# Two-layer trunk of gated attention and convolution with RMS normalisation

A Trainium2 kernel in Tile, and a series of changes to it. Each change is traced through the code, then its result is given.

The kernel runs two layers over 256 tokens of width 1024, kept as two 128-row tiles `xs`. Input and output projection weights stream on the SP queue into six `raw` slots, are split into a high and a low float32r part by ScalarE and VectorE, and TensorE sums three products per weight tile in PSUM. Each layer normalises and transposes `xs`, projects it, runs the forgetting, compressed and two softmax attention branches and the convolution, gates them, and adds the output projection back to `xs`. SP, TensorE and GpSimd follow code order, as do VectorE and ScalarE in the layer-0 prologue; elsewhere those two may be reordered. Semaphores generated from the recorded reads and writes of each tile order the engines, and each tag shares a fixed number of slots.

## The inputs

The reference program's inputs, by name, type and shape:

~~~text
x: float32 [1, 256, 1024]
norm_g: float32 [2, 1024]
w_in: float32 [2, 1024, 3612]
fox_b: float32 [2, 4]
conv_w: float32 [2, 31, 256]
conv_b: float32 [2, 256]
conv_ln_g: float32 [2, 256]
conv_ln_b: float32 [2, 256]
conv_pw: float32 [2, 256, 256]
cmp_pe_k: float32 [2, 32, 64]
cmp_pe_v: float32 [2, 32, 64]
cmp_k_w1: float32 [2, 2048, 256]
cmp_k_w2: float32 [2, 256, 64]
cmp_v_w1: float32 [2, 2048, 256]
cmp_v_w2: float32 [2, 256, 64]
w_out: float32 [2, 1024, 1024]
final_g: float32 [1024]
~~~

## The kernel

This version passes the check below. Parts that the changes do not touch are left out, as marked.

~~~python
import math
from contextlib import ExitStack, nullcontext
import numpy as np
import concourse.bass as bass
import concourse.tile as tile
from concourse import mybir
from concourse._compat import with_exitstack
F32 = mybir.dt.float32
F32R = mybir.dt.float32r
AF = mybir.ActivationFunctionType
ALU = mybir.AluOpType
AX = mybir.AxisListType
PS = bass.MemoryType.PSUM
L, T, DM = 2, 256, 1024
YW = 288
RAW, HILO = 6, 8
AHEAD = 4
WARM = 5, 3
LAG = 1
EPS = 1e-6
NEG = -1e30
GELU_C = math.sqrt(2.0 / math.pi)
FQ, FK, FV, FF, FG, GLU, CG = 0, 256, 512, 768, 772, 1028, 1540
NQ, NKC, NVC, NKS, NVS, NKW, NVW, NGL, NGT = 1796, 2308, 2436, 2564, 2692, 2820, 2948, 3076, 3100
HEAD_PERM = np.concatenate(
    [np.r_[j * 64:(j + 1) * 64, (4 + j) * 64:(5 + j) * 64] for j in range(4)])
def _r(a, n):
    return np.arange(a, a + n)
S_COLS = np.concatenate([
# ... lines 30 to 35 left out
NS = len(S_COLS) // 128
A_COLS = np.concatenate([_r(NVS, 128), _r(NVW, 128), _r(NGL, 24)])
B_COLS = np.concatenate([_r(FV, 256), _r(FF, 4)])
NA, NB = len(A_COLS), len(B_COLS)
O_ROWS = np.concatenate([_r(0, 512), 512 + HEAD_PERM])
SM = {}
_o = 0
for _n, _w in (("cw", 64), ("cb", 2), ("lg", 2), ("lb", 2), ("pek", 32), ("pev", 32), ("fb", 4)):
    SM[_n] = (_o, _w)
    _o += _w
SM_N = _o
W2 = {"w2k": (0, 128), "w2v": (128, 128), "pw": (256, 512)}
W2_N = 768
CF = {}
_o = 0
for _n, _w in (("gc", 8), ("id", 128), ("ck", 256), ("sk", 256),
               ("cc", 16), ("sc", 16), ("s4", 32), ("sh", 32), ("vm", 8), ("val", 2), ("fx", 6), ("mk", 384), ("cm", 32), ("hm", 4)):
    CF[_n] = (_o, _w)
    _o += _w
CF_N = _o
CF0 = 136
def _consts():
    c = np.zeros((128, CF_N), np.float32)
    def put(n, a):
        o, w = CF[n]
        c[:, o:o + w] = a
    p = np.arange(128)
    put("id", np.eye(128))
    tri = np.zeros((128, 2, 256))
    for t in range(2):
        tri[:, t, :] = (p[:, None] + 128 * t) <= np.arange(256)[None, :]
    inv = (np.float32(500000.0) ** (-np.arange(0, 16, 2, dtype=np.float32) / np.float32(16))).astype(np.float32)
    d = p % 64
    def tables(pos):
        ang = pos.astype(np.float32)[None, :] * inv[d % 8][:, None]
        rot = (d < 16)[:, None]
        cos = np.where(rot, np.cos(ang.astype(np.float64)), 1.0)
        sin = np.where(rot, np.sin(ang.astype(np.float64)), 0.0) * np.where(d < 8, -1.0, 1.0)[:, None]
        return cos.astype(np.float32), sin.astype(np.float32)
    cos, sin = tables(np.arange(256))
    put("ck", cos)
    put("sk", sin)
    cos, sin = tables(np.arange(16) * 16 + 31)
    put("cc", cos * np.float32(0.5))
    put("sc", sin * np.float32(0.5))
    put("s4", np.tile(np.eye(32), (4, 1)))
    put("sh", np.tile(0.5 * np.eye(32), (4, 1)))
    vm = np.zeros((128, 4, 2))
    for g in range(2):
        for j in range(4):
            vm[g * 64 + j * 16:g * 64 + j * 16 + 16, j, g] = 0.5
    put("vm", vm.reshape(128, 8))
    put("val", np.stack([p >= 31, np.ones(128)], 1))
    i = p % 32
    put("fx", np.stack([i == 0, i == 1, (i == 2) | (i == 3), (i == 0) | (i == 1),
                        -1.0 * (i == 2), -1.0 * (i == 3)], 1))
    q = p[:, None]
    diag = np.where(q >= p[None, :], 0.0, NEG)
    put("mk", np.concatenate([diag, np.zeros((128, 128)), diag], 1))
    put("hm", (p[:, None] // 32) == np.arange(4)[None, :])
    n = np.arange(16)[None, :]
    put("cm", np.concatenate([np.where((16 * n + 31 <= q + 128 * t) & (n < 15), 0.0, NEG) for t in range(2)], 1))
    return c, tri.reshape(128, 512)
SWAP8 = list(range(8, 16)) + list(range(0, 8)) + list(range(16, 32))
@with_exitstack
def trunk(ctx, tc, a, out, dbg=None):
    nc = tc.nc
    ve, sc, gp, te = nc.vector, nc.scalar, nc.gpsimd, nc.tensor
    cp = ctx.enter_context(tc.tile_pool(name="cp", bufs=1))
    wp = ctx.enter_context(tc.tile_pool(name="wp", bufs=1))
    pp = ctx.enter_context(tc.tile_pool(name="pp", bufs=1, space=PS))
    dp = ctx.enter_context(tc.tile_pool(name="dp", bufs=1, space=bass.MemoryType.DRAM))
    E = mybir.EngineType
    ctx.enter_context(tc.manual_schedule(engines={E.SP, E.PE, E.Pool}))
    def psum(tag, bufs, nm):
        return pp.tile([128, 512], F32, name=nm, tag=tag, bufs=bufs)
    def pz(nm):
        return psum("z", 2, nm)
    def pscore(nm):
        return psum("s", 3, nm)
    def ppt(nm):
        return psum("pt", 2, nm)
    def po(nm):
        return psum("o", 1, nm)
    KS = ((0, 3), (3, 3), (6, 2))
    cf = cp.tile([128, CF_N], F32, name="cf")
    xs = [cp.tile([128, DM], F32, name=f"x{t}", tag="x", bufs=2) for t in range(2)]
    sms = [None] * L
    def C(n, i=None):
        o, w = CF[n]
        return cf[:, o:o + w] if i is None else cf[:, o + i:o + i + 1]
    def load_x(t):
        nc.sync.dma_start(xs[t], a["x"][t * 128:(t + 1) * 128])
    def load_sm(l):
        sms[l] = cp.tile([128, SM_N], F32, name=f"sm_{l}", tag="sm", bufs=2)
        nc.sync.dma_start(sms[l], a["sm"][l])
    S_ORDER = (2, 3, 4, 5, 12, 13, 14, 15, 6, 7, 8, 9, 0, 1, 10, 11, "w1", 16, 17, 18, 19, 20, 21, 22, 23)
    queue = []
    parts = []
    for l in range(L):
        for i, (nw, n1) in enumerate((("A", NA),) * 3 + (("B", NB),) * 3):
            k, n = KS[i % 3]
            queue.append(((nw, i % 3, l), a["w" + nw][l, :, k * n1:(k + n) * n1], n * n1))
            parts.append(((nw, i % 3, l), n * n1))
        queue.append(lambda l=l: load_sm(l))
        for i in S_ORDER:
            if i == "w1":
                for m in range(2):
                    for q in range(4):
                        queue.append((("w1", m, q, l), a["w1"][l, m, q], 1024))
                continue
            queue.append((("S", i, l), a["wS"][l, i], 1024))
            parts.append((("S", i, l), 1024))
            if i == 3:
                if l == 0:
                    queue.append(lambda: nc.sync.dma_start(cf[:, CF0:], a["cf"][:, CF0:]))
                queue.append((("tri", l), a["tri"], 512))
        for i in range(8):
            queue.append((("O", i, l), a["wo"][l, i // 4, i % 4], 1024))
            parts.append((("O", i, l), 1024))
    raws, split, held = {}, {}, [0]
    marks = [{}]
    def mark():
        at = {}
        for i in reversed(nc.cur_bb.bb.instructions):
            if i.engine in (E.DVE, E.Activation) and i.engine not in at and i.name not in formed:
                at[i.engine] = i
            if len(at) == 2:
                break
        marks.append(at)
    formed = set()
    def behind(engine, made):
# ... lines 168 to 171 left out
    def pump():
        while queue and (callable(queue[0]) or held[0] < RAW):
            q = queue.pop(0)
            if callable(q):
                q()
                continue
            key, src, n = q
            w = wp.tile([128, 1024], F32, name="w" + "_".join(map(str, key)), tag="raw", bufs=RAW)
            nc.sync.dma_start(w[:, :n], src)
            raws[key] = w[:, :n]
            held[0] += 1
    def used(n):
        held[0] -= n
        pump()
    def split_hi():
        key, n = parts.pop(0)
        nm = "w" + "_".join(map(str, key))
        w = raws.pop(key)
        hi = wp.tile([128, 1024], F32R, name=nm + "h", tag="hi", bufs=HILO)[:, :n]
        lo = wp.tile([128, 1024], F32R, name=nm + "l", tag="lo", bufs=HILO)[:, :n]
        behind(E.Activation, lambda: sc.copy(hi, w))
        split[key] = hi, lo
        def low():
            behind(E.DVE, lambda: ve.tensor_tensor(lo, w, hi.bitcast(F32), op=ALU.subtract))
            used(1)
        return low
    def split_next():
        if not parts or parts[0][0] not in raws:
            return False
        split_hi()()
        return True
    def need(key, ahead=AHEAD):
        while key not in split:
            assert split_next(), key
        n = sum(1 for k in split)
        while n < ahead + 1 and split_next():
            n += 1
        return split[key]
    load_x(0)
    load_x(1)
    gB = []
    def load_g(src, nm):
        g = cp.tile([128, DM], F32, name=nm, tag="gB", bufs=1)
        nc.sync.dma_start(g, bass.AP(tensor=src.tensor, offset=src.offset, ap=[[0, 128], [1, DM]]))
        gB.append(g)
    idle = cp.tile([128, 1], F32R, name="idle", tag="mx", bufs=4)
    ve.memset(idle.bitcast(F32), 1.0)
    nc.scalar.dma_start(cf[:, 0:CF0], a["cf"][:, 0:CF0])
    pump()
    def turn(n):
        p = po("turn")
        for i in range(n):
            te.matmul(p, idle.broadcast_to([128, 128]), idle.broadcast_to([128, 512]), start=True, stop=True)
    turn(WARM[0])
    g0p = [pscore(f"g0p{i}") for i in range(2)]
    for i in range(8):
        te.transpose(g0p[i // 4][:, i % 4 * 128:(i % 4 + 1) * 128], C("gc", i).broadcast_to([128, 128]), C("id"))
    turn(WARM[1])
    gB.append(None)
    ybuf = [[dp.tile([128, YW], F32, name=f"ybuf{l}{i}") for i in range(2)] for l in range(L)]
    hTh = cp.tile([128, 8, 256], F32R, name="hTh")
    hTl = cp.tile([128, 8, 256], F32R, name="hTl")
    mixh, mixl = hTh, hTl
    mhalf = cp.tile([128, 2], F32, name="mhalf")
    gp.memset(mhalf, -0.5)
    klz = [cp.tile([128, 512], F32R, name=f"klz{g}") for g in range(2)]
    kcx = [cp.tile([128, 32], F32R, name=f"kcx{g}") for g in range(2)]
    for g in range(2):
        gp.memset(klz[g][(1 - g) * 64:(2 - g) * 64].bitcast(F32), 0.0)
        gp.memset(kcx[g][(1 - g) * 64:(2 - g) * 64].bitcast(F32), 0.0)
    halves = [(slice(g * 64, (g + 1) * 64), slice((1 - g) * 64, (2 - g) * 64)) for g in range(2)]
    class Norm:
        def __init__(self, l):
            self.l = l
            self.ms = cp.tile([128, 6], F32, name=f"ms_{l}", tag="ms", bufs=2)
            self.rs = cp.tile([128, 2], F32, name=f"rs_{l}", tag="rs", bufs=2)
            self.hs = {}
        def squares(self, t, engines="sv"):
            if t not in self.hs:
                self.hs[t] = cp.tile([128, DM], F32, name=f"h{t}_{self.l}", tag="P", bufs=3)
            for i, e in enumerate(engines):
                c = slice(i * 512, (i + 1) * 512)
                h, x, ms = self.hs[t][:, c], xs[t][:, c], self.ms[:, 3 * t + i:3 * t + i + 1]
                if e == "s":
                    sc.activation(h, x, AF.Square, scale=1.0 / 32.0, accum_out=ms)
                elif e == "v":
                    ve.scalar_tensor_tensor(h, x, 1.0 / 1024.0, x, op0=ALU.mult, op1=ALU.mult, accum_out=ms)
        def rms(self, t):
            ms, r = self.ms[:, 3 * t:3 * t + 3], self.rs[:, t:t + 1]
            ve.tensor_scalar(r, ms[:, 0:1], ms[:, 1:2], EPS, op0=ALU.add, op1=ALU.add)
            gp.tensor_tensor(r, r, mhalf[:, 0:1], op=ALU.pow)
        def scale(self, t):
            h, r = self.hs[t], self.rs[:, t:t + 1]
            for i, c in enumerate((slice(0, 512), slice(512, 1024))):
                g = gB[self.l][:, c] if self.l else g0p[i]
                ve.scalar_tensor_tensor(h[:, c], xs[t][:, c], r, g, op0=ALU.mult, op1=ALU.mult)
            return h
        def norm(self, t):
            self.squares(t, "ss" if t else "sv")
            self.rms(t)
            return self.scale(t)
        def trans_hi(self, t, banks):
            h = self.hs.pop(t)
            self.ps = getattr(self, "ps", {})
            for k4 in range(2):
                p = banks[k4](f"hp{t}{k4}_{self.l}")
                for i in range(4):
                    k = k4 * 4 + i
                    te.transpose(p[:, i * 128:(i + 1) * 128], h[:, k * 128:(k + 1) * 128], C("id"))
                pv = self.ps[t, k4] = p.rearrange("p (k c) -> p k c", k=4)
                sc.copy(hTh[:, k4 * 4:k4 * 4 + 4, t * 128:(t + 1) * 128], pv)
# ... lines 283 to 290 left out
    def store(t, h):
        for c in (slice(0, 512), slice(512, 1024)):
            nc.sync.dma_start(out[t * 128:(t + 1) * 128, c], h[:, c])
    def last_norm(t, cols, fin):
        ms, r, g, x = fin.ms, fin.rs[:, t:t + 1], gB[L], xs[t]
        c0, n = cols.start, cols.stop - cols.start
        if c0 == 0:
            fin.h = cp.tile([128, DM], F32, name="hlast", tag="P", bufs=3)
        h = fin.h[:, cols]
        if cols.stop < DM:
            i = 3 + (c0 > 0)
            sc.activation(h, x[:, cols], AF.Square, scale=1.0 / 32.0, accum_out=ms[:, i:i + 1])
# ... lines 303 to 308 left out
        ve.tensor_tensor(r, ms[:, 3:4], ms[:, 5:6], op=ALU.add)
        gp.tensor_tensor(r, r, mhalf[:, 0:1], op=ALU.pow)
        ve.tensor_tensor(h, x[:, cols], g[:, cols], op=ALU.mult)
        sc.mul(fin.h[:, 0:512], fin.h[:, 0:512], r)
        ve.tensor_scalar(fin.h[:, 512:], fin.h[:, 512:], r, None, op0=ALU.mult)
        store(t, fin.h)
    cur = Norm(0)
    for l in range(L):
        def nm(s):
            return f"{s}_{l}"
# ... lines 319 to 325 left out
        vsw = cp.tile([128, 2, 256], F32, name=nm("vsw"), tag="vsw", bufs=1)
        fv = cp.tile([128, 2, 256], F32, name=nm("fv"), tag="fv", bufs=1)
        gl = cp.tile([128, 2, 24], F32, name=nm("gl"), tag="gl", bufs=1)
        ff = cp.tile([128, 2, 4], F32, name=nm("ff"), tag="ff", bufs=1)
# ... lines 330 to 353 left out
        def s(i, ahead=AHEAD):
            mark()
            hi, lo = need(("S", i, l), ahead)
            if i % 2 == 0:
                bank[i // 2] = pz(nm(f"ps{i}"))
            o = bank[i // 2][:, (i % 2) * 256:(i % 2 + 1) * 256]
            hi = hi.rearrange("p (k c) -> p k c", k=8)
            lo = lo.rearrange("p (k c) -> p k c", k=8)
            for k in range(8):
                te.matmul(o, hi[:, k], hTh[:, k], start=k == 0, stop=False)
                te.matmul(o, hi[:, k], hTl[:, k], start=False, stop=False)
                te.matmul(o, lo[:, k], hTh[:, k], start=False, stop=k == 7)
            del split["S", i, l]
        def s2(i):
            return bank.pop(i // 2).rearrange("p (i t) -> p i t", i=2)
        def rope(src, cos, sin, shape, name):
            r = cp.tile([128, 512], F32, name=nm(name + "r"), tag="rr", bufs=2)
            u = cp.tile([128, 512], F32, name=nm(name + "u"), tag="ru", bufs=2)
# ... lines 372 to 381 left out
            return uv
        def masked(o, x, m, mx):
            ve.tensor_tensor_reduce(o, x, m, -1.0, 3.0e38, ALU.add, ALU.min, mx)
        def scaled(x, r):
            ve.tensor_scalar(x, x, r, None, op0=ALU.mult)
        sgt = [None]
        def gates(i):
            p = s2(16 + 2 * i)
            u = cp.tile([128, 2, 256], F32, name=nm(f"tg{i}"), tag="tg", bufs=1)
            sc.activation(u, p, AF.Tanh, scale=0.5)
            ve.scalar_tensor_tensor(sgt[0][:, 2 * i:2 * i + 2], u, 1.0, p, op0=ALU.add, op1=ALU.mult)
        def mixed(c0, n, src, scale, cols=slice(0, 256)):
            m = sgt[0][:, c0:c0 + n, cols]
            ve.scalar_tensor_tensor(m, m, scale, src, op0=ALU.mult, op1=ALU.mult)
# ... lines 396 to 400 left out
        yc = cp.tile([128, 2, 256], F32, name=nm("yc"), tag="yc", bufs=1)
        ypad = cp.tile([128, 2, YW], F32, name=nm("ypad"), tag="xp", bufs=2)
        gp.memset(ypad[:, :, 0:30], 0.0)
        gp.memset(ypad[:, :, 286:], 0.0)
        pconv = {}
        def glu(i):
            p = s2(2 + 2 * i)
            th = cp.tile([128, 512], F32, name=nm(f"th{i}"), tag="tg", bufs=1)[:, 0:256]
            sc.activation(th, p[:, 1], AF.Tanh, scale=0.5)
            ve.scalar_tensor_tensor(ypad[:, i, 30:286], th, 1.0, p[:, 0], op0=ALU.add, op1=ALU.mult)
            y = ybuf[l][i]
            gp.dma_start(y, ypad[:, i])
            yr = cp.tile([128, 4, 284], F32, name=nm(f"yr{i}"), tag="yr", bufs=2)
            for j in range(4):
                gp.dma_start(yr[j * 32:(j + 1) * 32], bass.AP(
                    tensor=y.tensor, offset=y.offset + j, ap=[[YW, 32], [32 * YW, 4], [1, 284]]))
            pconv[i] = yr
        def taps(i):
            if i == 0:
                sgt[0] = cp.tile([128, 2, 32, 32], F32, name=nm("cw"), tag="sg", bufs=1)
            cw = sgt[0][:, i]
            behind(E.DVE, lambda: ve.tensor_tensor(
                cw, C("sh").unsqueeze(1).broadcast_to([128, 32, 32]),
                S("cw")[:, i * 32:(i + 1) * 32].unsqueeze(2).broadcast_to([128, 32, 32]), op=ALU.mult))
            pconv[i] = pconv[i], cw.rearrange("p (g q) c -> p g q c", g=4)
        def conv():
            p = pscore(nm("pcn"))
            for i in range(2):
                yr, w = pconv[i]
                for q in range(8):
                    for g in range(4):
                        te.matmul(p[g * 32:(g + 1) * 32, i * 256:(i + 1) * 256], w[:, g, q], yr[:, g, 4 * q:4 * q + 256],
                                  start=q == 0, stop=q == 7)
            sgt[0] = cp.tile([128, 8, 256], F32, name=nm("sg"), tag="sg", bufs=1)
            for i in range(2):
                sc.activation(yc[:, i], p[:, i * 256:(i + 1) * 256], AF.Identity, bias=S("cb")[:, i:i + 1])
        ln = {}
        def ln_stats():
            pt = ln["p"] = ppt(nm("lnp"))
            st = cp.tile([128, 2, 6], F32, name=nm("st"), tag="st", bufs=1)
            mv = ln["mv"] = cp.tile([128, 2, 2], F32, name=nm("mv"), tag="mv", bufs=1)
            rv = ln["rv"] = cp.tile([128, 2], F32, name=nm("rv"), tag="rv", bufs=1)
            for t in range(2):
                for c in range(2):
                    o = t * 256 + c * 128
                    te.transpose(pt[:, o:o + 128], yc[:, c, t * 128:(t + 1) * 128], C("id"))
            for t in range(2):
                ve.bn_stats(st[:, t], pt[:, t * 256:(t + 1) * 256])
                ve.bn_aggr(mv[:, t], st[:, t])
            ve.tensor_scalar(rv, mv[:, :, 1], EPS, None, op0=ALU.add)
            gp.tensor_tensor(rv, rv, mhalf[:, :2], op=ALU.pow)
            yn = ln["yn"] = cp.tile([128, 2, 256], F32, name=nm("yn"), tag="rr", bufs=2)
            for t in range(2):
                ve.tensor_scalar(yn[:, t], pt[:, t * 256:(t + 1) * 256], mv[:, t, 0:1], rv[:, t:t + 1],
                                 op0=ALU.subtract, op1=ALU.mult)
        def ln_swish():
            yn = ln["yn"]
            pn = ppt(nm("lnq"))
            for t in range(2):
                for c in range(2):
                    te.transpose(pn[:, c * 256 + t * 128:c * 256 + t * 128 + 128], yn[:, t, c * 128:(c + 1) * 128],
                                 C("id"))
            yl = cp.tile([128, 2, 256], F32, name=nm("yl"), tag="rr", bufs=2)
            yt = ln["yt"] = cp.tile([128, 2, 256], F32, name=nm("yt"), tag="ru", bufs=2)
            for c in range(2):
                sc.activation(yl[:, c], pn[:, c * 256:(c + 1) * 256], AF.Identity, bias=S("lb")[:, c:c + 1],
                              scale=S("lg")[:, c:c + 1])
            sc.activation(yt, yl, AF.Tanh, scale=0.5)
            ve.scalar_tensor_tensor(yt, yt, 1.0, yl, op0=ALU.add, op1=ALU.mult)
# ... lines 470 to 478 left out
        gate = cp.tile([128, 2, 8, 3], F32, name=nm("gate"), tag="gate", bufs=1)
        fa = cp.tile([128, 8], F32, name=nm("fa"), tag="fa", bufs=1)
        fe = cp.tile([128, 8], F32, name=nm("fe"), tag="fe", bufs=1)
        ls = cp.tile([128, 8], F32, name=nm("ls"), tag="ls", bufs=1)
# ... lines 483 to 488 left out
        def forget():
            ffv = ff.rearrange("p t h -> p (t h)")
            lsr = cp.tile([128, 512], F32R, name=nm("lsr"), tag="ru", bufs=2)
# ... lines 492 to 501 left out
        def triangle():
            fx["tri"] = cp.tile([128, 512], F32R, name=nm("tri"), tag="PT", bufs=4)
            sc.copy(fx["tri"], raws.pop(("tri", l)))
            used(1)
        def cumulate():
# ... lines 507 to 511 left out
            cc = cp.tile([128, 512], F32, name=nm("cc"), tag="rr", bufs=2)
# ... lines 513 to 516 left out
        def bias_rows():
            ch, cl = fx["cc"]
            cLR = cp.tile([128, 512], F32R, name=nm("cLR"), tag="vbd", bufs=1)
            cL, cR = cLR[:, 0:256], cLR[:, 256:512]
            ct = cp.tile([128, 512], F32, name=nm("ct"), tag="ru", bufs=2)
# ... lines 522 to 526 left out
            cLh = [cp.tile([128, 2, 256], F32R, name=nm(f"cLh{i}"), tag=f"kh{i}", bufs=1) for i in range(2)]
# ... lines 528 to 530 left out
        def fox_q():
            fq = fx["q"] = cp.tile([128, 2, 2, 256], F32R, name=nm("fq"), tag="P", bufs=3)
# ... lines 533 to 537 left out
        def fox_k0():
            fx["k"] = cp.tile([128, 2, 2, 256], F32R, name=nm("fk"), tag="P", bufs=3)
            fx["kl"] = [cp.tile([128, 2, 256], F32R, name=nm(f"fklz{g}"), tag="xp", bufs=2) for g in range(2)]
# ... lines 541 to 559 left out
        BR = ((0, slice(0, 128)), (1, slice(128, 384)))
        def fox_exp(h):
            i, g = h // 2, h % 2
            if g == 0:
                fP[i] = cp.tile([128, 2, 384], F32, name=nm(f"fP{i}"), tag="P", bufs=3)
                fmx[i] = cp.tile([128, 4], F32, name=nm(f"fmx{i}"), tag="mx", bufs=4)
                fsu[i] = cp.tile([128, 4], F32, name=nm(f"fsu{i}"), tag="su", bufs=4)
# ... lines 567 to 576 left out
        def fox_trans(i):
            for g in range(2):
# ... lines 579 to 581 left out
                PT = cp.tile([128, 512], F32, name=nm(f"fPT{i}{g}"), tag="PT", bufs=4)
                sc.copy(PT[:, :384], pt[:, :384])
                fpts[i, g] = PT
        def fox_pv():
            ofv = fx["o"] = po(nm("ofx")).rearrange("p (i t) -> p i t", i=2)
            for i in range(2):
                for c, kt in ((slice(0, 256), 0), (slice(256, 384), 1)):
                    for g in range(2):
                        vc = slice((2 * i + g) * 64, (2 * i + g) * 64 + 64)
                        te.matmul(ofv[g * 64:(g + 1) * 64, i, kt * 128:], fv[:, kt, vc], fpts[i, g][:, c],
                                  start=i == 0 and kt == 0, stop=i == 1 and kt == 1)
        kh, qs2 = [], []
        krope = {}
        def keys_rope():
            krope[0] = rope(s2(6), C("ck").unsqueeze(1).broadcast_to([128, 2, 256]),
                            C("sk").unsqueeze(1).broadcast_to([128, 2, 256]), (2, 256), "k").rearrange("p i t -> p (i t)")
        def keys_split():
            kr = krope[0]
            kh.extend(cp.tile([128, 512], F32R, name=nm(f"kh{g}"), tag=f"kh{g}", bufs=1) for g in range(2))
            for g in range(2):
                sc.copy(kh[g], kr)
            for g, (r, r2) in enumerate(halves):
                ve.tensor_tensor(klz[g][r], kr[r], kh[g][r].bitcast(F32), op=ALU.subtract)
                sc.copy(kh[g][r2], kh[g][r].bitcast(F32))
        def query(i):
            if not qs2:
                qs2.extend(cp.tile([128, 4, 256], F32R, name=nm(f"qs{g}"), tag=f"qs{g}", bufs=1) for g in range(2))
            q = rope(s2(8 + 2 * i), C("ck").unsqueeze(1).broadcast_to([128, 2, 256]),
                     C("sk").unsqueeze(1).broadcast_to([128, 2, 256]), (2, 256), f"q{i}")
            for g, (r, r2) in enumerate(halves):
                hi = qs2[g][r, 2 * i:2 * i + 2]
                sc.mul(hi, q[r], 0.125)
                ve.scalar_tensor_tensor(qs2[g][r2, 2 * i:2 * i + 2], q[r], 0.125, hi.bitcast(F32), op0=ALU.mult,
                                        op1=ALU.subtract)
        cm = {}
        def blocks():
            pkv = s2(0)
            w2[0] = cp.tile([128, W2_N], F32, name=nm("w2"), tag="w2", bufs=1)
            nc.sync.dma_start(w2[0], a["w2"][l])
            for i in range(2):
                xp = cp.tile([128, 16, 2, 16], F32, name=nm(f"xp{i}"), tag="xp", bufs=2)
                gp.memset(xp[:, :, :, 15:16], 0.0)
                pe = S(("pek", "pev")[i]).rearrange("p (j b) -> p j b", j=2)
                for g in range(2):
                    for l2 in range(2):
                        r = slice(g * 64, (g + 1) * 64)
                        v = pkv[r, i, l2:]
                        v = bass.AP(tensor=v.tensor, offset=v.offset, ap=[list(v.ap[0]), [2, 16], [16, 15]])
                        ve.tensor_tensor(xp[l2 * 64:(l2 + 1) * 64, :, g, 0:15], v,
                                         pe[r, l2, :].unsqueeze(2).broadcast_to([64, 16, 15]), op=ALU.add)
                cm["x", i] = xp.rearrange("p l g n -> p l (g n)")
        def compress(i):
            ph = pscore(nm(f"ph{i}"))
            for q in range(4):
                w = raws.pop(("w1", i, q, l)).rearrange("p (k c) -> p k c", k=4)
                for j in range(4):
                    te.matmul(ph[j * 32:(j + 1) * 32, :256], cm["x", i][:, q * 4 + j, :], w[:, j, :],
                              start=q == 0, stop=q == 3)
                used(1)
            if i == 0:
                cm["part"] = cp.tile([128, 2, 256], F32, name=nm("part"), tag="tg", bufs=1)
            sc.copy(cm["part"][:, i], ph[:, :256])
        gk = cp.tile([128, 2, 32], F32, name=nm("gk"), tag="gk", bufs=1)
        gv = cp.tile([128, 4, 4, 16], F32, name=nm("gv"), tag="gv", bufs=1)
        hid = cp.tile([128, 128], F32, name=nm("hid"), tag="hid", bufs=1)
        g1 = cp.tile([128, 128], F32, name=nm("g1"), tag="g1", bufs=1)
        g2 = cp.tile([128, 128], F32, name=nm("g2"), tag="g2", bufs=1)
        def hidden():
            hT = ppt(nm("hidT"))
            for i in range(2):
                for m in range(2):
                    te.matmul(hT[:, i * 64 + m * 32:i * 64 + m * 32 + 32], cm["part"][:, i, m * 128:(m + 1) * 128],
                              C("s4"), start=True, stop=True)
            ve.tensor_copy(hid, hT[:, :128])
            ve.tensor_tensor(g1, hid, hid, op=ALU.mult)
            ve.tensor_scalar(g1, g1, 0.044715, 1.0, op0=ALU.mult, op1=ALU.add)
            ve.tensor_tensor(g1, g1, hid, op=ALU.mult)
            sc.activation(g2, g1, AF.Tanh, scale=GELU_C)
        def gelu():
            ve.scalar_tensor_tensor(gk.rearrange("p m c -> p (m c)"), g2[:, 0:64], 1.0, hid[:, 0:64],
                                    op0=ALU.add, op1=ALU.mult)
            hv = hid[:, 64:128].rearrange("p (m n) -> p m n", n=16)
            tv = g2[:, 64:128].rearrange("p (m n) -> p m n", n=16)
            ve.scalar_tensor_tensor(tv, tv, 1.0, hv, op0=ALU.add, op1=ALU.mult)
            ve.tensor_copy(gv, tv.unsqueeze(2).broadcast_to([128, 4, 4, 16]))
        def compressed_kv():
            pk = cm["pk"] = pscore(nm("pkv"))
            w2k = S("w2k").rearrange("p (m d) -> p m d", m=2)
            w2v = S("w2v").rearrange("p (m d) -> p m d", m=2)
            for g in range(2):
                for m in range(2):
                    te.matmul(pk[g * 64:(g + 1) * 64, 0:16], w2k[:, m], gk[:, m, g * 16:(g + 1) * 16],
                              start=m == 0, stop=m == 1)
            for m in range(2):
                te.matmul(pk[:, 16:80], gv[:, 2 * m:2 * m + 2].rearrange("p g j n -> p (g j n)"), w2v[:, m],
                          start=m == 0, stop=m == 1)
        def compressed():
            pk = cm["pk"]
            kc = rope(pk[:, 0:16], C("cc"), C("sc"), (16,), "kc")
            for g, (r, r2) in enumerate(halves):
                sc.copy(kcx[g][r, 0:16], kc[r])
                ve.tensor_tensor(kcx[g][r, 16:32], kc[r], kcx[g][r, 0:16].bitcast(F32), op=ALU.subtract)
                sc.copy(kcx[g][r2, 0:16], kcx[g][r, 0:16].bitcast(F32))
            vbd = cm["v"] = cp.tile([128, 4, 2, 64], F32, name=nm("vbd"), tag="vbd", bufs=1)
            ve.tensor_tensor(vbd.rearrange("p j g d -> p (j g) d"),
                             pk[:, 16:80].unsqueeze(1).broadcast_to([128, 8, 64]),
                             C("vm").unsqueeze(2).broadcast_to([128, 8, 64]), op=ALU.mult)
        sb, Ps, mxs, sus, PTs, on = {}, {}, {}, {}, {}, {}
        def scores(n, gs=(0, 1)):
            t, j = n // 4, n % 4
            qs = slice(t * 128, (t + 1) * 128)
            def qk2(o, g, k):
                te.matmul(o, qs2[g][:, j, qs], k(kh[g]), start=True, stop=False)
                te.matmul(o, qs2[g][:, j, qs], k(klz[g]), start=False, stop=True)
            if t == 0:
                p = pscore(nm(f"sw{n}"))
                for g in range(2):
                    qk2(p[:, g * 256:(g + 1) * 256].rearrange("p (b c) -> p b c", b=2), g,
                        lambda x: x.rearrange("p (b c) -> p b c", b=2)[:, :, 0:128])
                sb[n] = [[p[:, (2 * g + b) * 128:(2 * g + b + 1) * 128] for b in range(2)] for g in range(2)]
            else:
                for g in gs:
                    p = pscore(nm(f"sw{n}{g}"))
                    qk2(p, g, lambda x: x)
                    sb.setdefault(n, []).append([p[:, b * 256:(b + 1) * 256] for b in range(2)])
        def exps(n, gs=(0, 1)):
            t = n // 4
            nk = 128 * (t + 1)
            if gs[0] == 0:
                Ps[n] = cp.tile([128, 2, 2, nk], F32, name=nm(f"P{n}"), tag="P", bufs=3)
                mxs[n] = cp.tile([128, 4], F32, name=nm(f"mx{n}"), tag="mx", bufs=4)
                sus[n] = cp.tile([128, 4], F32, name=nm(f"su{n}"), tag="su", bufs=4)
            P, mx, su = Ps[n], mxs[n], sus[n]
            msk = C("mk")[:, 0:128] if t == 0 else C("mk")[:, 128:384]
            for g in gs:
                for b in range(2):
                    c = 2 * g + b
                    masked(P[:, g, b], sb[n][g][b], msk, mx[:, c:c + 1])
                    sc.activation(P[:, g, b], P[:, g, b], AF.Exp, bias=mx[:, c:c + 1], scale=-1.0,
                                  accum_out=su[:, c:c + 1])
        def norms(n):
            t, j = n // 4, n % 4
            su = sus[n]
            co = cp.tile([128, 2, 2], F32, name=nm(f"co{n}"), tag="co", bufs=4)
            ve.reciprocal(su, su)
            gt = gate[:, t].rearrange("p (g j) b -> p g j b", g=2)[:, :, j]
            sv = su.rearrange("p (g b) -> p g b", g=2)
            ve.tensor_tensor(co[:, :, 0], sv[:, :, 0], gt[:, :, 2], op=ALU.mult)
            ve.tensor_tensor(co[:, :, 1], sv[:, :, 1], gt[:, :, 1], op=ALU.mult)
            for g in range(2):
                for b in range(2):
                    scaled(Ps[n][:, g, b], co[:, g, b:b + 1])
        def trans(n):
# ... lines 735 to 737 left out
            for g in range(2):
                Pg = Ps[n][:, g].rearrange("p b c -> p (b c)")
                if t == 1 or g == 0:
                    pt = ppt(nm(f"pt{n}{g}"))
                    PT = cp.tile([128, 512], F32, name=nm(f"PT{n}{g}"), tag="PT", bufs=4)
                o = 0 if t == 1 else g * 256
                for b in range(nb):
                    te.transpose(pt[:, o + b * 128:o + (b + 1) * 128], Pg[:, b * 128:(b + 1) * 128], C("id"))
                if t == 1 or g == 1:
                    sc.copy(PT, pt)
                PTs[n].append(PT[:, o:o + nb * 128])
        def pv(n):
            t, j = n // 4, n % 4
# ... lines 751 to 758 left out
        def cmp_scores(t):
            qs = slice(t * 128, (t + 1) * 128)
            p = (pz if t else ppt)(nm(f"cs{t}"))
            for g in range(2):
                for j in range(4):
                    te.matmul(p[:, (4 * g + j) * 32:(4 * g + j + 1) * 32], qs2[g][:, j, qs], kcx[g], start=True,
                              stop=True)
            pv4 = p[:, 0:256].rearrange("p (h b n) -> p h b n", h=8, b=2)
            pf = cp.tile([128, 8, 16], F32, name=nm(f"pcm{t}"), tag="pcm", bufs=2)
            cmx = cp.tile([128, 8], F32, name=nm(f"cmx{t}"), tag="cmx", bufs=2)
            csu = cp.tile([128, 8], F32, name=nm(f"csu{t}"), tag="csu", bufs=2)
            ve.tensor_tensor(pf, pv4[:, :, 0], C("cm")[:, 16 * t:16 * t + 16].unsqueeze(1).broadcast_to([128, 8, 16]),
                             op=ALU.add)
            ve.tensor_tensor(pf, pf, pv4[:, :, 1], op=ALU.add)
            ve.tensor_reduce(cmx, pf, axis=AX.X, op=ALU.max)
            ve.tensor_tensor(pf, pf, cmx.unsqueeze(2).broadcast_to([128, 8, 16]), op=ALU.subtract)
            sc.activation(pf, pf, AF.Exp)
            return pf, csu
        def cmp_norm(t, pf, csu):
            ve.tensor_reduce(csu, pf, axis=AX.X, op=ALU.add)
            ve.reciprocal(csu, csu)
            ve.tensor_tensor(csu, csu, gate[:, t, :, 0], op=ALU.mult)
            ve.tensor_tensor(pf, pf, csu.unsqueeze(2).broadcast_to([128, 8, 16]), op=ALU.mult)
        def cmp_trans(t, pf):
            pt = ppt(nm(f"ptc{t}"))
            te.transpose(pt[:, 0:128], pf.rearrange("p h n -> p (h n)"), C("id"))
            PTc[t] = cp.tile([128, 128], F32, name=nm(f"PTc{t}"), tag="PTc", bufs=1)
            sc.copy(PTc[t], pt[:, 0:128])
        def pv_cmp(t):
            for j in range(4):
                te.matmul(on[t][:, j], cm["v"][:, j].rearrange("p g d -> p (g d)"), PTc[t], start=False, stop=j == 3)
        def wo(n, k):
            return [x.rearrange("p (k c) -> p k c", k=2)[:, k % 2] for x in need(("O", 4 * n + k // 2, l))]
# ... lines 792 to 798 left out
            for k in ks:
                hi, lo = wo(n, k)
                te.matmul(p[:, :nc_], mixl[:, k, tok], hi[:, cs], start=False, stop=k == 7)
        def residual(t, c, n, p):
            ve.tensor_tensor(xs[t][:, c:c + n], p[:, :n], xs[t][:, c:c + n], op=ALU.add)
        with tc.manual_schedule(engines={E.SP, E.PE, E.Pool} | ({E.DVE, E.Activation} if l == 0 else set())):
            if l == 0:
                cur.squares(0)
                cur.squares(1, "s-")
                cur.rms(0)
                cur.scale(0)
                lows = [split_hi()]
                cur.trans_hi(0, (ppt, ppt))
                cur.squares(1, "-v")
                cur.rms(1)
                cur.trans_lo(0, 0)
                lows.pop()()
                cur.scale(1)
                lows = [split_hi(), split_hi()]
                pa = [mprod(0, "A", NA, "h")]
                cur.trans_hi(1, (pscore, po))
                cur.trans_lo(0, 1)
                for f in lows:
                    f()
                lows = [split_hi() for i in range(3)]
                pa.append(mprod(1, "A", NA, "h"))
                mprod(0, "A", NA, "lt", pa[0])
                cur.trans_lo(1, 0)
                cur.trans_lo(1, 1)
                for f in lows:
                    f()
                mprod(1, "A", NA, "lt", pa[1])
                mprod(0, "B", NB)
            else:
                need(("B", 2, l), 0)
                mprod(0, "A", NA)
                mprod(0, "B", NB)
                cur.trans(1)
                mprod(1, "A", NA)
        mark()
# ... lines 839 to 872 left out
        s(9)
        fox_trans(0)
        fox_norm(1)
        query(0)
        s(0)
        fox_trans(1)
        keys_split()
        s(1)
        blocks()
        s(10, 1)
        compress(0)
        fox_pv()
        compress(1)
        s(11, 1)
        query(1)
        hidden()
        gelu()
        load_g(a["norm_g"][1] if l == 0 else a["final_g"], nm("gn"))
        scores(0)
        scores(1)
        exps(0)
        norms(0)
        exps(1)
        need(("S", 17, l), 0)
        conv()
        cs = {}
        for n in range(8):
            t = n // 4
            trans(n)
            if n < 7:
                norms(n + 1)
            if n < 2:
                scores(n + 2)
            elif n < 6:
                scores(n + 2, (0,))
            if n == 0:
                s(16)
                ln_stats()
                compressed_kv()
                compressed()
                exps(2)
                s(17)
                gates(0)
                mixed(0, 2, fx["o"], 0.5)
            elif n == 1:
                s(18)
                exps(3)
                s(19)
                ln_swish()
                gates(1)
            elif n == 2:
                s(20)
                cs[0] = cmp_scores(0)
                exps(4, (0,))
                scores(4, (1,))
                s(21)
# ... lines 929 to 992 left out
        else:
# ... lines 994 to 1001 left out
            for i in range(4, 8):
                del split["O", i, l]
        cur = nxt
def _layout(inputs):
    i = {k: np.asarray(v) for k, v in inputs.items()}
    def ktile(w, k):
        return np.ascontiguousarray(w.reshape(L, k, 128, w.shape[-1]).transpose(0, 2, 1, 3))
    w = ktile(i["w_in"], 8)
    wS = np.ascontiguousarray(w[..., S_COLS].reshape(L, 128, 8, NS, 128).transpose(0, 3, 1, 2, 4)).reshape(
        L, NS, 128, 1024)
    wA = np.ascontiguousarray(w[..., A_COLS]).reshape(L, 128, 8 * NA)
    wB = np.ascontiguousarray(w[..., B_COLS]).reshape(L, 128, 8 * NB)
    wo = ktile(i["w_out"][:, O_ROWS, :], 8).reshape(L, 128, 4, 2, 2, 512)
    wo = np.ascontiguousarray(wo.transpose(0, 4, 2, 1, 3, 5)).reshape(L, 2, 4, 128, 1024)
    w1 = np.stack([ktile(i["cmp_k_w1"], 16), ktile(i["cmp_v_w1"], 16)], 1)
    w1 = np.ascontiguousarray(w1.reshape(L, 2, 128, 4, 1024).transpose(0, 1, 3, 2, 4))
    def chan(v):
        return v.reshape(L, 2, 128).transpose(0, 2, 1)
    def pe(v):
        v = v.reshape(L, 16, 2, 64).transpose(0, 3, 2, 1).reshape(L, 64, 32)
        return np.concatenate([v, v], axis=1)
    parts = {
        "w2k": ktile(i["cmp_k_w2"], 2).reshape(L, 128, 128), "w2v": ktile(i["cmp_v_w2"], 2).reshape(L, 128, 128),
        "pw": ktile(i["conv_pw"], 2).reshape(L, 128, 512),
        "cw": np.pad(i["conv_w"], ((0, 0), (0, 1), (0, 0))).reshape(L, 8, 4, 8, 32).transpose(0, 2, 4, 3, 1).reshape(
            L, 128, 64),
        "cb": chan(i["conv_b"]), "lg": chan(i["conv_ln_g"]), "lb": chan(i["conv_ln_b"]),
        "pek": pe(i["cmp_pe_k"]), "pev": pe(i["cmp_pe_v"]),
        "fb": np.broadcast_to(i["fox_b"][:, None, :], (L, 128, 4)),
    }
    cf, tri = _consts()
    tri = tri.astype(np.float32)
    cf[:, :8] = i["norm_g"][0].reshape(8, 128).T
    sm = np.ascontiguousarray(np.concatenate([parts[n] for n in SM], axis=2))
    w2 = np.ascontiguousarray(np.concatenate([parts[n] for n in W2], axis=2))
    return {
        "x": np.ascontiguousarray(i["x"].reshape(T, DM)), "norm_g": np.ascontiguousarray(i["norm_g"]),
        "final_g": np.ascontiguousarray(i["final_g"]), "wS": wS, "wA": wA, "wB": wB, "wo": wo, "w1": w1,
        "sm": sm, "w2": w2, "cf": cf, "tri": tri,
    }
def kernel(**inputs):
    import concourse.bacc as _bacc
# ... lines 1044 to 1046 left out
    for name, v in _layout(inputs).items():
        arrays[f"in_{name}"] = v
        aps[name] = nc.dram_tensor(f"in_{name}", v.shape, mybir.dt.from_np(v.dtype), kind="ExternalInput").ap()
    out = nc.dram_tensor("out", (T, DM), F32, kind="ExternalOutput").ap()
    with tile.TileContext(nc, schedule_with_timeline_sim=True) as tc:
        trunk(tc, aps, out)
    r = _run(nc, [arrays], core_ids=[0])
    return r.results[0]["out"].reshape(1, T, DM)
~~~

## The check

Each version is built for the chip and then run in the instruction-level simulator with its race detector on. The run must end, and the outputs must be finite and agree with the reference within bounds. A version can fail by a data race (a PSUM bank conflict among them), a semaphore race, a deadlock, NaN or inf, wrong values, a read of memory that it has not written, or a refusal by the build. The simulator fills memory that was never written with NaN and refuses most reads of bytes that still belong to an earlier tile. Tile gives a tile its slot at its first write; tiles of one tag take their slots in the order in which the code first writes them, while other ready work may be reordered; a deadlock over slots is found when the kernel is built.

## Change 1, to the kernel above

~~~diff
--- before.py
+++ after.py
@@ -148,7 +148,7 @@
             parts.append((("S", i, l), 1024))
             if i == 3:
                 if l == 0:
-                    queue.append(lambda: nc.sync.dma_start(cf[:, CF0:], a["cf"][:, CF0:]))
+                    queue.append(lambda: nc.sync.dma_start(cf[:, 128:], a["cf"][:, 128:]))
                 queue.append((("tri", l), a["tri"], 512))
         for i in range(8):
             queue.append((("O", i, l), a["wo"][l, i // 4, i % 4], 1024))
~~~

The second constant load on the SP queue now starts at column 128 of `cf` instead of `CF0` (136), so it rewrites eight columns the first load also fills. Two things are to be checked: whether the second write of `cf[:, 128:136]` is ordered against the first load and all readers of `C("id")`, and whether those readers need no load queued behind it on SP.

With `("gc", 8), ("id", 128)` at the front of the table, `C("id")` is `cf[:, 8:136]`. `nc.scalar.dma_start(cf[:, 0:CF0], a["cf"][:, 0:CF0])` fills columns 0 to 135, so columns 128 to 135 now have two writers on two queues. The Trainium skill's DMA page says that only a completion semaphore orders two transfers. Both name the tile `cf`, whose accesses are tracked, so the SP load waits for the first load and for transposes coded before it, and later readers wait for the SP load. Both copy the same source columns, so the values do not change.

The load stands in `queue` directly behind `("S", 3, 0)`. The first `pump` stops with six raw tiles held, so two `used(1)` calls must come first. The transposes that it may wait for fill `g0p` or belong to `trans_hi`. They need the ACT-queue load and `xs`, loaded by `load_x(0)` and `load_x(1)`, which are first on SP. The `A` weights used between them are among those six. No wait points to a load further back on SP, so the queue advances.

Verdict: it passes the check.

Result: the version passed the check.

## Change 2, on top of change 1

This one passes the check and is taken as given; a later change starts from it.

~~~diff
--- before.py
+++ after.py
@@ -15,7 +15,7 @@
 YW = 288
 RAW, HILO = 6, 8
 AHEAD = 4
-WARM = 5, 3
+WARM = 4, 2
 LAG = 1
 EPS = 1e-6
 NEG = -1e30
@@ -48,12 +48,11 @@
 W2_N = 768
 CF = {}
 _o = 0
-for _n, _w in (("gc", 8), ("id", 128), ("ck", 256), ("sk", 256),
+for _n, _w in (("id", 128), ("ck", 256), ("sk", 256),
                ("cc", 16), ("sc", 16), ("s4", 32), ("sh", 32), ("vm", 8), ("val", 2), ("fx", 6), ("mk", 384), ("cm", 32), ("hm", 4)):
     CF[_n] = (_o, _w)
     _o += _w
 CF_N = _o
-CF0 = 136
 def _consts():
     c = np.zeros((128, CF_N), np.float32)
     def put(n, a):
@@ -214,18 +213,22 @@
         g = cp.tile([128, DM], F32, name=nm, tag="gB", bufs=1)
         nc.sync.dma_start(g, bass.AP(tensor=src.tensor, offset=src.offset, ap=[[0, 128], [1, DM]]))
         gB.append(g)
-    idle = cp.tile([128, 1], F32R, name="idle", tag="mx", bufs=4)
+    idle = cp.tile([128, 512], F32R, name="idle", tag="rr", bufs=2)
     ve.memset(idle.bitcast(F32), 1.0)
-    nc.scalar.dma_start(cf[:, 0:CF0], a["cf"][:, 0:CF0])
+    ones = cp.tile([1, 128], F32, name="ones", tag="mx", bufs=4)
+    gp.memset(ones, 1.0)
+    g0 = cp.tile([128, DM], F32, name="g0", tag="gB", bufs=1)
+    nc.scalar.dma_start(g0[0:1], a["norm_g"][0:1])
+    nc.scalar.dma_start(cf[:, 0:128], a["cf"][:, 0:128])
     pump()
     def turn(n):
         p = po("turn")
         for i in range(n):
-            te.matmul(p, idle.broadcast_to([128, 128]), idle.broadcast_to([128, 512]), start=True, stop=True)
+            te.matmul(p, idle[:, 0:128], idle, start=True, stop=True)
     turn(WARM[0])
     g0p = [pscore(f"g0p{i}") for i in range(2)]
-    for i in range(8):
-        te.transpose(g0p[i // 4][:, i % 4 * 128:(i % 4 + 1) * 128], C("gc", i).broadcast_to([128, 128]), C("id"))
+    for i in range(2):
+        te.matmul(g0p[i], ones, g0[0:1, i * 512:(i + 1) * 512], start=True, stop=True)
     turn(WARM[1])
     gB.append(None)
     ybuf = [[dp.tile([128, YW], F32, name=f"ybuf{l}{i}") for i in range(2)] for l in range(L)]
@@ -879,22 +882,22 @@
         keys_split()
         s(1)
         blocks()
-        s(10, 1)
-        compress(0)
-        fox_pv()
-        compress(1)
-        s(11, 1)
-        query(1)
-        hidden()
-        gelu()
         load_g(a["norm_g"][1] if l == 0 else a["final_g"], nm("gn"))
         scores(0)
         scores(1)
         exps(0)
         norms(0)
         exps(1)
+        s(10, 1)
+        s(11, 1)
+        query(1)
+        fox_pv()
+        compress(0)
+        conv()
+        compress(1)
+        hidden()
+        gelu()
         need(("S", 17, l), 0)
-        conv()
         cs = {}
         for n in range(8):
             t = n // 4
@@ -908,14 +911,14 @@
             if n == 0:
                 s(16)
                 ln_stats()
-                compressed_kv()
-                compressed()
                 exps(2)
                 s(17)
                 gates(0)
                 mixed(0, 2, fx["o"], 0.5)
             elif n == 1:
                 s(18)
+                compressed_kv()
+                compressed()
                 exps(3)
                 s(19)
                 ln_swish()
@@ -1031,7 +1034,6 @@
     }
     cf, tri = _consts()
     tri = tri.astype(np.float32)
-    cf[:, :8] = i["norm_g"][0].reshape(8, 128).T
     sm = np.ascontiguousarray(np.concatenate([parts[n] for n in SM], axis=2))
     w2 = np.ascontiguousarray(np.concatenate([parts[n] for n in W2], axis=2))
     return {
~~~

## Change 3, on top of change 2

~~~diff
--- before.py
+++ after.py
@@ -48,7 +48,7 @@
 W2_N = 768
 CF = {}
 _o = 0
-for _n, _w in (("id", 128), ("ck", 256), ("sk", 256),
+for _n, _w in (("gc", 8), ("id", 128), ("ck", 256), ("sk", 256),
                ("cc", 16), ("sc", 16), ("s4", 32), ("sh", 32), ("vm", 8), ("val", 2), ("fx", 6), ("mk", 384), ("cm", 32), ("hm", 4)):
     CF[_n] = (_o, _w)
     _o += _w
~~~

The eight-column `gc` entry returns to the front of the `CF` table, moving `id` and every later constant eight columns along while both `cf` loads keep their split at column 128. Two things are to be checked: whether every column of `C("id")` is written before the first transpose reads it, and whether no code still needs values in the `gc` columns.

With `("gc", 8)` first, `C("id")` is `cf[:, 8:136]`. In the version it starts from, `nc.scalar.dma_start(cf[:, 0:128], a["cf"][:, 0:128])` writes columns 0 to 127, and columns 128 to 135 come only from the load of `cf[:, 128:]`, queued behind `("S", 3, 0)`. The first `pump` takes the six `A` and `B` parts, reaches `RAW` = 6 and stops before `("S", 2, 0)`. It goes on only at a `used(1)`, and the first in the prologue is inside `lows.pop()()`.

`cur.trans_hi(0, (ppt, ppt))` stands above that line, and each of its `te.transpose` calls reads all of `C("id")`. The second load is coded after this read, so the read does not wait for it. The load must wait for the read instead. Eight of the 128 identity columns are unwritten there, and on a chip tokens 120 to 127 would be formed from leftover bytes.

The `gc` columns themselves have no reader, since `g0p` comes from `ones` and `g0`. The first transpose of `hs[0]` reads `cf` memory that nothing has filled.

Verdict: it reads memory that it has not written, or goes out of bounds.

Result: the version read memory that it had not written, or went out of bounds.

~~~text
RuntimeError: Attempt to read data for sbuf tensor cf_68 (id: 6) accessed memory that's partially uninitialized
~~~

## Change 4, to the kernel above

~~~diff
--- before.py
+++ after.py
@@ -916,6 +916,8 @@
                 mixed(0, 2, fx["o"], 0.5)
             elif n == 1:
                 s(18)
+                compressed_kv()
+                compressed()
                 exps(3)
                 s(19)
                 ln_swish()
@@ -1031,7 +1033,6 @@
     }
     cf, tri = _consts()
     tri = tri.astype(np.float32)
-    cf[:, :8] = i["norm_g"][0].reshape(8, 128).T
     sm = np.ascontiguousarray(np.concatenate([parts[n] for n in SM], axis=2))
     w2 = np.ascontiguousarray(np.concatenate([parts[n] for n in W2], axis=2))
     return {
~~~

Calls to `compressed_kv()` and `compressed()` are added at `n == 1` beside those at `n == 0`, and the line of `_layout` that fills `cf[:, :8]` from `norm_g` is removed. Two things are to be checked: whether the `gc` columns transposed into `g0p` hold the layer-0 gain, and whether the repeated `rope` gets an `rr` slot while `yn` still awaits `ln_swish`.

`_consts` begins with `c = np.zeros((128, CF_N), np.float32)`, and its `put` calls cover `id`, `ck` and the rest but never `gc`. The removed line of `_layout` was the only printed writer of columns 0 to 7, so the array sent to the chip holds zeros there. The eight transposes spread `C("gc", i)` along the free dimension of `g0p`, which makes both banks zero. For layer 0 `scale` takes `g0p[i]` as `g` and forms x times `r` times `g`, so `hs[0]` and `hs[1]` are zero. `trans_hi` copies zeros to `hTh`, and layer 0's projections get zeros in place of the normalised rows.

Tag `rr` has two slots. `yn` holds one until the transposes in `ln_swish`. The first `rope` tile takes the other and, since `rope` returns `uv`, gives it back; the repeat can use it after that. The repeat rewrites `kcx` with equal values and makes a new `vbd` tile, so it stops nothing. The kernel ends with finite outputs, computed from a layer-0 gain of zero, which disagree with the reference.

Verdict: it gives wrong values.

Result: the version gave wrong values.

~~~text
output 0 (1, 256, 1024): relative error 1.397e+00 (under 2e-2 is asked for); farthest at (0, 231, 912): -7.403278827667236 for 11.412227630615234
~~~
